# A change to a kernel

A Trainium2 kernel in raw Bass. Each change is traced through the code before it is run; then its result is given, and at the end why.

## The inputs

From the reference program:

~~~python
D_MODEL = 1024
BATCH = 1
SEQ = 256
DEPTH = 1
MLSTM_HEADS = 4
MLSTM_WIDTH = D_MODEL
MLSTM_HEAD_DIM = MLSTM_WIDTH // MLSTM_HEADS
MLSTM_CHUNK = 64
CONV_WIDTH = 4
ATTN_PATTERNS = ((128, 1), (512, 4), (2048, 16))
ATTN_GROUP_HEADS = 4
ATTN_HEAD_DIM = 128
ATTN_HEADS = ATTN_GROUP_HEADS * len(ATTN_PATTERNS)
ATTN_WIDTH = ATTN_HEADS * ATTN_HEAD_DIM
ATTN_OUT_WIDTH = ATTN_GROUP_HEADS * ATTN_HEAD_DIM
ATTN_BLOCK = 128
ALIBI_MAX_BIAS = 8.0
N_EXPERTS = 16
N_EXPERT_GROUPS = 4
EXPERTS_PER_GROUP = N_EXPERTS // N_EXPERT_GROUPS
TOP_K = 2
D_FF_EXPERT = 512
IN_SPLITS = (MLSTM_WIDTH, MLSTM_WIDTH, MLSTM_WIDTH, MLSTM_WIDTH, 2 * MLSTM_HEADS,
             ATTN_WIDTH, ATTN_WIDTH, ATTN_WIDTH, D_MODEL, D_MODEL)
IN_COLS = sum(IN_SPLITS)
EPS = 1e-6
kernel_name = "hybrid_mlstm_dilated_alibi_moe_block"
_drawn_inputs = setup_inputs
def setup_inputs(seed: int = 0) -> dict:
    key = jax.random.key(seed)
    ks = jax.random.split(key, 24)
    nrm = lambda k, shape, s: jax.random.normal(k, shape, jnp.float32) * s
    D, H = D_MODEL, MLSTM_HEADS
    i_b = nrm(ks[5], (DEPTH, H), 0.1)
    f_b = jnp.linspace(3.0, 6.0, H, dtype=jnp.float32)[None, :] + nrm(ks[6], (DEPTH, H), 0.1)
    return {
        "x": nrm(ks[0], (BATCH, SEQ, D), 1.0),
        "c": nrm(ks[1], (BATCH, D), 1.0),
        "ada_w": nrm(ks[2], (DEPTH, D, 6 * D), 0.5 * D ** -0.5),
        "ada_b": nrm(ks[3], (DEPTH, 6 * D), 0.02),
        "w_in": nrm(ks[4], (DEPTH, D, IN_COLS), D ** -0.5),
        "mlstm_conv": nrm(ks[7], (DEPTH, CONV_WIDTH, 2 * MLSTM_WIDTH), CONV_WIDTH ** -0.5),
        "mlstm_gate_b": jnp.concatenate([i_b, f_b], axis=-1),
        "mlstm_norm_g": 1.0 + nrm(ks[8], (DEPTH, MLSTM_WIDTH), 0.02),
        "w_branch_m": nrm(ks[9], (DEPTH, MLSTM_WIDTH, D), MLSTM_WIDTH ** -0.5),
        "w_branch_a": nrm(ks[10], (DEPTH, ATTN_OUT_WIDTH, D), ATTN_OUT_WIDTH ** -0.5),
        "w_out": nrm(ks[11], (DEPTH, D, D), D ** -0.5),
        "router_w": nrm(ks[12], (D, N_EXPERTS), D ** -0.5),
        "router_b": nrm(ks[13], (N_EXPERTS,), 0.01),
        "w_gate_e": nrm(ks[14], (DEPTH, N_EXPERTS, D, D_FF_EXPERT), D ** -0.5),
        "w_up_e": nrm(ks[15], (DEPTH, N_EXPERTS, D, D_FF_EXPERT), D ** -0.5),
        "w_down_e": nrm(ks[16], (DEPTH, N_EXPERTS, D_FF_EXPERT, D), D_FF_EXPERT ** -0.5),
        "norm_mix_g": 1.0 + nrm(ks[17], (DEPTH, D), 0.02),
        "norm_ffn_g": 1.0 + nrm(ks[18], (DEPTH, D), 0.02),
        "final_norm_g": 1.0 + nrm(ks[19], (D,), 0.02),
    }
def setup_inputs(seed=0):
    import zlib
    import numpy as np
    out = dict(_drawn_inputs(seed))
    spreads = {}
    factors = {'mlstm_norm_g': 8.0, 'norm_mix_g': 5.663, 'norm_ffn_g': 2.811, 'final_norm_g': 2.838}
    for name, (base, spread) in spreads.items():
        noise = np.random.default_rng([zlib.crc32(name.encode()), seed]).standard_normal(out[name].shape)
        drawn = base * np.exp(spread * noise) if base else spread * noise
        out[name] = __import__('jax').numpy.asarray(drawn.astype(out[name].dtype))
    for name, factor in factors.items():
        out[name] = (out[name] * factor).astype(out[name].dtype)
    return out
~~~

## The kernel

This version passes the check below. Parts that the changes do not touch are left out, as marked.

~~~python
import math
from contextlib import ExitStack
import concourse.bass as bass
from concourse import mybir
ALU = mybir.AluOpType
ACT = mybir.ActivationFunctionType
F32 = mybir.dt.float32
F32R = mybir.dt.float32r
I32 = mybir.dt.int32
AX_X = mybir.AxisListType.X
P = 128
D = 1024
KT = D // P
T = 256
TT = T // P
NB = 512
KB = 4
EPS = 1e-6
NEG = -1e30
MH, MD = 4, 256
AH, AD, AG = 12, 128, 3
AM = AH // AG
PATTERNS = ((128, 1), (512, 4), (2048, 16))
NE, FF = 16, 512
GROUPS, PER = 4, 4
SLOTS = 64
VISITS = T // SLOTS
RAW, RING = 4, 3
IF_AT = 4 * D
IF_N = 2 * MH
IN_GROUPS = (
    [("qk", c, True) for c in range(0, 2 * D, NB)]
    + [("vm", c, False) for c in range(2 * D, 3 * D, NB)]
    + [("qa", c, True) for c in range(IF_AT + IF_N, IF_AT + IF_N + 1536, NB)]
    + [("ka", c, True) for c in range(IF_AT + IF_N + 1536, IF_AT + IF_N + 3072, NB)]
    + [("va", c, False) for c in range(IF_AT + IF_N + 3072, IF_AT + IF_N + 4608, NB)]
    + [("o", c, False) for c in range(3 * D, 4 * D, NB)]
    + [("gm", c, True) for c in range(IF_AT + IF_N + 4608, IF_AT + IF_N + 4608 + D, NB)]
    + [("ga", c, True) for c in range(IF_AT + IF_N + 4608 + D, IF_AT + IF_N + 4608 + 2 * D, NB)]
)
GROUP_LIST = IN_GROUPS + [("bm", 0, True), ("bm", NB, True), ("ba", 0, True), ("ba", NB, True),
                          ("wo", 0, False), ("wo", NB, False)]
EARLY = 3
BLOCKS = [(_g, _h * KB, _h == 0, _h == 1) for _h in range(2) for _g in range(EARLY)]
for _g, (_kind, _c, _cm) in list(enumerate(GROUP_LIST))[EARLY:]:
    _halves = 1 if _kind == "ba" else 2
    for _h in range(_halves):
        BLOCKS.append((_g, _h * KB, _h == 0, _h == _halves - 1))
LAST_BLOCK = {g: b for b, (g, _, _, end) in enumerate(BLOCKS) if end}
NBLK = len(BLOCKS)
BLK_IN = 2 * len(IN_GROUPS)
AHEAD = RING - 1
CONV_AT = {3: (0, 0), 4: (0, 1), 5: (1, 0), 6: (1, 1), 7: (2, 0), 8: (3, 0), 9: (3, 1), 10: (2, 1)}
GATES_AT, CUMSUM_AT, GATE_T_AT, GATE_BACK_AT = 9, 11, 12, 13
SCORE_M_AT = [14 + 2 * h for h in range(MH)]
VALUE_M_AT = [15 + 2 * h for h in range(MH)]
M_SCALE_AT = 22
MASKS_AT = 24
SCORE_A_AT = [28, 31, 34, 37]
TURN_A_AT = [30, 33, 36, 39]
VALUE_A_AT = [31, 34, 37, 40]
M_OUT_AT = 35
M_TURN_AT = [BLK_IN - 2, BLK_IN - 1]
FFN_COL_AT, SHIFT_LOGIT_AT = (42, 43), 44
BCAST_AT = {45: 0, 46: 3}
ADA_FIRST = 8
ADA_REST = 16
ADA_PE = (0,)
ADA_DVE = (1, 4, 5, 2, 3, 6, 7)
ADA_AT = {s: ADA_FIRST + i for i, s in enumerate([12, 13, 14, 15, 17, 18, 19, 21, 22, 23, 25, 26, 27, 30, 33, 36])}
STREAM = ([("ada", a) for a in (0, 1, 4, 5)] + [("w", 0), ("w", 1), ("ada", 2), ("ada", 3), ("w", 2)]
          + [("ada", 6), ("ada", 7), ("w", 3)])
for _s in range(2, NBLK):
    if _s + AHEAD < NBLK:
        STREAM.append(("w", _s + AHEAD))
    if _s in ADA_AT:
        STREAM.append(("ada", ADA_AT[_s]))
POS = {item: n for n, item in enumerate(STREAM)}
CHUNKS = 8
PAIR_CHUNKS = (("gate", 0), ("up", 0), ("gate", 1), ("up", 1), ("down", 0), ("down", 1))
BODY = 8
def build(nc, A, out):
    with ExitStack() as ctx:
        base = (nc.sbuf_base + 63) // 64 * 64
        ctx.enter_context(nc.sbuf_tensor("arena", [P, (nc.sbuf_usable_end - base) // 4 - 32], F32))
        K = 1024
        def at(name, kib, shape, dt=F32):
            return nc.alloc_sbuf_tensor_at(name, shape, dt, offset=base + int(kib * K))
        small_at = [192 * K]
        def small(name, shape, dt=F32):
            n = 4
            for s in shape[1:]:
                n *= s
            t = nc.alloc_sbuf_tensor_at(name, shape, dt, offset=base + small_at[0])
            small_at[0] += (n + 31) // 32 * 32
            assert base + small_at[0] <= nc.sbuf_usable_end - 256, (name, small_at[0])
            return t
        def sem(name):
            return ctx.enter_context(nc.semaphore(name))
        raw = [at(f"raw{i}", 8 * i, [P, KB, NB]) for i in range(RAW)]
        hi = [at(f"hi{i}", 32 + 8 * i, [P, KB, NB], F32R) for i in range(RING)]
        lo = [at(f"lo{i}", 56 + 8 * i, [P, KB, NB], F32R) for i in range(RING)]
        u_hi = at("u_hi", 80, [P, KT, T], F32R)
        u_lo = at("u_lo", 88, [P, KT, T], F32R)
# ... lines 105 to 156 left out
        w_m = turned[:, 0, :]
        p_m = turned[:, 1, :]
        dist_i = turned[:, 2, 0:T].bitcast(I32)
        dist_m = turned[:, 0, 0:T].bitcast(I32)
        vec = small("vec", [P, 104])
        rows = turned[:, 1, 0:P]
        cs = small("cs", [P, KT])
        st = small("st", [P, 40])
        chan = small("chan", [P, 3, KT])
        w_if = small("w_if", [P, KT, IF_N])
        wif = small("wif", [P, KT, 2 * IF_N], F32R)
        gate_b = small("gate_b", [P, IF_N])
        gm = small("gm", [P, 12, TT, MH])
        neg_row = h_m[0:MH, 0, 0:T]
        run_row = small("run_row", [MH, T])
        am = small("am", [P, 8])
        rw = small("rw", [P, KT, NE])
        rb = small("rb", [P, NE])
        ffn_col = small("ffn_col", [P, 2, KT])
        logit_shift = small("logit_shift", [P, NE])
        w_pair = small("w_pair", [P, TT, 2])
        many = small("many", [P, 2])
        many_i = small("many_i", [P, 2], I32)
        ps = [ctx.enter_context(nc.psum_tensor(f"ps{i}", [P, 512], F32)) for i in range(8)]
        x_loaded, c_loaded, rows_loaded, small_loaded, bias_loaded = (sem(n) for n in (
            "x_loaded", "c_loaded", "rows_loaded", "small_loaded", "bias_loaded"))
        raw_loaded = [sem(f"raw_loaded{i}") for i in range(RAW)]
        ada_done, ada_turned = sem("ada_done"), sem("ada_turned")
        hi_ready, lo_ready, block_done = sem("hi_ready"), sem("lo_ready"), sem("block_done")
        evac_act, evac_dve = sem("evac_act"), sem("evac_dve")
        consts_ready, acc_zero = sem("consts_ready"), sem("acc_zero")
        pool_step, act_step, dve_step = sem("pool_step"), sem("act_step"), sem("dve_step")
        pe_side, act_side, dve_side = sem("pe_side"), sem("act_side"), sem("dve_side")
        qk_ready = sem("qk_ready")
        x_again, fin_loaded = sem("x_again"), sem("fin_loaded")
        ring_loaded = [sem(f"ring_loaded{i}") for i in range(CHUNKS)]
        onehot_ready, slots_turned, gathered, xe_ready, scat_ready = (sem(n) for n in (
            "onehot_ready", "slots_turned", "gathered", "xe_ready", "scat_ready"))
        gate_up_half = sem("gate_up_half")
        gate_up_done, sg_ready, he_ready, he_turned, he_t_ready, down_done, y_ready = (sem(n) for n in (
            "gate_up_done", "sg_ready", "he_ready", "he_turned", "he_t_ready", "down_done", "y_ready"))
        moe_done, out_ready, stored = (sem(n) for n in ("moe_done", "out_ready", "stored"))
        order = {"pe": [], "act": [], "dve": []}
        def plan():
            pe, act, dve = order["pe"], order["act"], order["dve"]
            pe += ["x_t", "vec_t", "mod_col0"]
            act += ["c_silu", "x_ss", "x_sqrt", "x_up", "u_hi0"]
            dve += ["x_var", "x_norm", "vec", "chan0", "u_f32_0", "u_lo0"]
            for s in range(NBLK):
                if s == 0:
                    dve += ["chan1", "u_f32_1"]
                if s == 1:
                    act += ["u_hi1", "wif_hi"]; dve += ["u_lo1", "wif_lo"]
                if s == EARLY - 1:
                    pe.append("mod_col1")
                if s in CONV_AT:
                    act.append(f"conv{s}")
                if s == GATES_AT:
                    pe.append("gates"); dve.append("gate_abs"); act += ["gate_exp", "gate_ln"]
# ... lines 216 to 270 left out
        made = {"pe": 0, "act": 0, "dve": 0}
        def after(eng, *events):
            for e in events:
                engine, count = where[e]
                eng.wait_ge(side_sem[engine], count)
        def event(ins, name):
            engine, count = where[name]
            made[engine] += 1
            assert made[engine] == count, (name, made[engine], count)
            ins.then_inc(side_sem[engine], 1)
        def stepper(eng, s):
            count = [0]
            def step(ins):
                count[0] += 1
                ins.then_inc(s, 1)
                eng.wait_ge(s, count[0])
            return step
        conv_order = [g for g, half in CONV_AT.values() if half == 1]
        def evac_engine(g):
            return "dve" if GROUP_LIST[g][0] in ("qk", "bm", "ba", "wo") else "act"
        def banks_of(g):
            n = g if g < EARLY else (g - EARLY) % 2
            return 2 * n, 2 * n + 1
        def evacuated(eng, g):
            e = evac_engine(g)
            groups = [x for x in range(len(GROUP_LIST)) if evac_engine(x) == e]
            if e == "dve":
                groups = conv_order + groups[len(conv_order):]
            eng.wait_ge(evac_dve if e == "dve" else evac_act, groups.index(g) + 1)
        def raw_here(eng, item):
            n = POS[item]
            eng.wait_ge(raw_loaded[n % RAW], 16 * (n // RAW + 1))
            return raw[n % RAW]
        def used_up(eng, item):
            kind, n = item
            if kind == "w":
                eng.wait_ge(lo_ready, n + 1)
            elif n in ADA_PE:
                eng.wait_ge(ada_turned, ADA_PE.index(n) + 1)
            else:
                eng.wait_ge(ada_done, ada_count(n))
        def ada_count(a):
            return ADA_DVE.index(a) + 1 if a < ADA_FIRST else a + 1 - len(ADA_PE)
        def block_source(item):
            kind, n = item
            if kind == "ada":
                c, h = n // 2, n % 2
                return A["ada_w"][0].rearrange("(p k) n -> p k n", k=KT)[:, KB * h:KB * (h + 1), c * NB:(c + 1) * NB]
            g, k0, _, _ = BLOCKS[n]
            name, c, _ = GROUP_LIST[g]
            w = {"bm": "w_branch_m", "ba": "w_branch_a", "wo": "w_out"}.get(name, "w_in")
            return A[w][0].rearrange("(k p) n -> p k n", p=P)[:, k0:k0 + KB, c:c + NB]
        def hm_bank(h, k):
            return ps[(0, 1, 4, 5)[2 * h + k // 2]][:, (k % 2) * T:(k % 2 + 1) * T]
        m_i, m_f, m_abs, m_lf, m_cum, m_ng, m_g, m_floor, m_den, m_ss, m_rec, m_tmp = range(12)
        block = ctx.enter_context(nc.Block())
        @block.sync
        def _(sp):
            sp.dma_start(cs[:], A["c"].rearrange("b (p k) -> (b p) k", k=KT)).then_inc(c_loaded, 16)
            sp.dma_start(x_in[:], A["x"][0].rearrange("(t p) n -> p t n", p=P)).then_inc(x_loaded, 16)
            for n, item in enumerate(STREAM):
                if n >= RAW:
                    used_up(sp, STREAM[n - RAW])
                sp.dma_start(raw[n % RAW][:], block_source(item)).then_inc(raw_loaded[n % RAW], 16)
                if item == ("w", EARLY + 1):
                    sp.wait_ge(acc_zero, 1)
                    sp.dma_start(mod[0:1, :, :], A["ada_b"][0:1, 2 * D:6 * D].rearrange("a (m n) -> a m n", m=4)
                                 ).then_inc(bias_loaded, 16)
                if item == ("w", BLK_IN + 4):
                    after(sp, "hm_t1")
                    sp.dma_start(x_res[:], A["x"][0].rearrange("(t p) n -> p t n", p=P)).then_inc(x_again, 16)
            matrices = {"gate": A["w_gate_e"][0], "up": A["w_up_e"][0], "down": A["w_down_e"][0]}
            per_pair = len(PAIR_CHUNKS)
            def load_half(c, h):
                matrix, m = PAIR_CHUNKS[c % per_pair]
                w = matrices[matrix][(2 * (c // per_pair) + m) % NE].rearrange("(k p) n -> p k n", p=P)
                k = w.shape[1] // 2
                dst = ring[c % CHUNKS][:].rearrange("p (k n) -> p k n", k=2 * k)
                sp.dma_start(dst[:, h * k:(h + 1) * k, :], w[:, h * k:(h + 1) * k, :]).then_inc(ring_loaded[c % CHUNKS], 16)
            def load_chunk(c):
                load_half(c, 0)
                load_half(c, 1)
            def refill(v, js):
                for j in js:
                    matrix, m = PAIR_CHUNKS[j % per_pair]
                    n = NE * v + (2 * (j // per_pair) + m + 1)
                    if matrix == "down":
                        sp.wait_ge(down_done, n)
                        load_chunk(CHUNKS + j)
                    elif matrix == "gate":
                        for h, used in enumerate((gate_up_half, gate_up_done)):
                            sp.wait_ge(used, n)
                            load_half(CHUNKS + j, h)
                            load_half(CHUNKS + j + 1, h)
            sp.wait_ge(block_done, BLK_IN + 4)
            load_chunk(0)
            load_chunk(1)
            after(sp, "y_lo1")
            load_chunk(2)
            for n in range(2):
                used_up(sp, STREAM[-1])
                load_chunk(3 + n)
            sp.wait_ge(block_done, NBLK)
            for c in range(5, CHUNKS):
                load_chunk(c)
            after(sp, "x1_1_t1")
            sp.dma_start(fin_g[:], A["final_norm_g"].rearrange("(a n) -> a n", a=1).broadcast_to([P, D])).then_inc(fin_loaded, 16)
            per_visit = 3 * NE
            refill(0, range(per_visit - CHUNKS))
            after(sp, "many")
            again = sp.value_load(many_i[0:1, 0:1], min_val=0, max_val=1)
            with sp.If(again == 1):
                refill(0, range(per_visit - CHUNKS, per_visit))
                with sp.Fori(1, VISITS - 1) as v:
                    refill(v, range(per_visit))
                refill(VISITS - 1, range(per_visit - CHUNKS))
            for t in range(TT):
                sp.wait_ge(out_ready, t + 1)
                sp.dma_start(out[0, t * P:(t + 1) * P, :], scratch[:, t, :]).then_inc(stored, 16)
            sp.wait_ge(stored, 16 * TT)
        @block.gpsimd
        def _(pool):
            step = stepper(pool, pool_step)
            step(nc.gpsimd.memset(ones[:], 1.0))
            step(nc.gpsimd.memset(neg_tri[:], 0.0))
            nc.gpsimd.affine_select(out=ident[:], in_=neg_tri[:], compare_op=ALU.not_equal, fill=1.0, base=0,
                                    pattern=[[-1, P]], channel_multiplier=1).then_inc(consts_ready, 1)
            nc.gpsimd.affine_select(out=tri_le[:], in_=ones[:], compare_op=ALU.is_ge, fill=0.0, base=0,
                                    pattern=[[1, P]], channel_multiplier=-1).then_inc(consts_ready, 1)
            pool.wait_ge(consts_ready, 2)
            nc.gpsimd.affine_select(out=neg_tri[:], in_=neg_tri[:], compare_op=ALU.is_ge, fill=NEG, base=0,
                                    pattern=[[1, P]], channel_multiplier=-1).then_inc(consts_ready, 1)
            nc.gpsimd.iota(dist_i, pattern=[[-1, T]], base=P, channel_multiplier=1).then_inc(consts_ready, 1)
            nc.gpsimd.memset(mod[:], 0.0).then_inc(acc_zero, 1)
            after(pool, "a_prob3")
            nc.gpsimd.iota(slot_id, pattern=[[1, SLOTS]], base=0, channel_multiplier=0,
                           allow_small_or_imprecise_dtypes=True).then_inc(consts_ready, 1)
            nc.gpsimd.affine_select(out=tri_lt, in_=ones[:], compare_op=ALU.is_ge, fill=0.0, base=-1,
                                    pattern=[[1, P]], channel_multiplier=-1).then_inc(consts_ready, 1)
        @block.scalar
        def _(act):
            A_ = nc.scalar.activation
            step = stepper(act, act_step)
            def split_hi(b):
                src = raw_here(act, ("w", b))
                if b >= RING:
                    act.wait_ge(block_done, b - RING + 1)
                nc.scalar.copy(hi[b % RING][:], src[:]).then_inc(hi_ready, 1)
            act.dma_start(rows[0:64, :], A["mlstm_conv"][0].rearrange("j (c p) -> (j c) p", p=P)).then_inc(rows_loaded, 16)
            act.dma_start(rows[64:72, :], A["norm_mix_g"][0].rearrange("(c p) -> c p", p=P)).then_inc(rows_loaded, 16)
            act.dma_start(rows[72:80, :], A["mlstm_norm_g"][0].rearrange("(c p) -> c p", p=P)).then_inc(rows_loaded, 16)
            act.dma_start(rows[80:96, :], A["ada_b"][0, 0:2 * D].rearrange("(c p) -> c p", p=P)).then_inc(rows_loaded, 16)
            act.dma_start(rows[96:104, :], A["norm_ffn_g"][0].rearrange("(c p) -> c p", p=P)).then_inc(rows_loaded, 16)
            act.wait_ge(c_loaded, 16)
            event(A_(cs[:], cs[:], ACT.Silu), "c_silu")
            act.wait_ge(x_loaded, 16)
            step(A_(h_m[:, 0, :], x_in[:, 0, :], ACT.Square, accum_out=st[:, 0:1]))
            event(A_(h_m[:, 0, :], x_in[:, 1, :], ACT.Square, accum_out=st[:, 1:2]), "x_ss")
            after(act, "x_var")
            event(A_(st[:, 4:6], st[:, 2:4], ACT.Sqrt), "x_sqrt")
            act.dma_start(w_if[:], A["w_in"][0].rearrange("(k p) n -> p k n", p=P)[:, :, IF_AT:IF_AT + IF_N]).then_inc(small_loaded, 16)
            act.dma_start(gate_b[:], A["mlstm_gate_b"][0:1, :].broadcast_to([P, IF_N])).then_inc(small_loaded, 16)
            act.dma_start(rw[:], A["router_w"].rearrange("(k p) n -> p k n", p=P)).then_inc(small_loaded, 16)
            act.dma_start(rb[:], A["router_b"].rearrange("(a n) -> a n", a=1).broadcast_to([P, NE])).then_inc(small_loaded, 16)
            after(act, "x_t")
            for n in range(4):
                ins = nc.scalar.copy(x_t[:, 2 * n:2 * n + 2, :], ps[4 + n][:].rearrange("p (c t) -> p c t", c=2))
            event(ins, "x_up")
            def u_split_hi(j):
                after(act, "x_up", f"chan{j}")
                for k in range(KB * j, KB * (j + 1)):
                    ins = A_(u_hi[:, k, :], x_t[:, k, :], ACT.Identity, scale=chan[:, 2, k:k + 1], bias=chan[:, 0, k:k + 1])
                event(ins, f"u_hi{j}")
            split_hi(0)
            u_split_hi(0)
            split_hi(1)
            for s in range(NBLK):
                if s + AHEAD < NBLK:
                    split_hi(s + AHEAD)
                if s == 1:
# ... lines 451 to 453 left out
                if s in CONV_AT:
# ... lines 455 to 459 left out
                    event(ins, f"conv{s}")
                if s - 1 in CONV_AT and CONV_AT[s - 1][1] == 1:
                    gq = CONV_AT[s - 1][0]
                    evacuated(act, gq)
                    A_(qk_m[:, 4 * gq:4 * gq + 4, :], qk_m[:, 4 * gq:4 * gq + 4, :], ACT.Silu).then_inc(qk_ready, 1)
                g, _, _, end = BLOCKS[s]
                kind, _, _ = GROUP_LIST[g]
                if end and evac_engine(g) == "act":
                    act.wait_ge(block_done, s + 1)
                    first = min(x for x, (n, _, _) in enumerate(GROUP_LIST) if n == kind)
                    j = g - first
                    banks = banks_of(g)
                    func = ACT.Sigmoid if kind in ("o", "gm", "ga") else ACT.Copy
                    if kind == "o" and j == 0:
                        after(act, "m_val3")
                    if kind == "gm" and j == 0:
                        after(act, "m_val3")
                    if kind == "qa" and j == 0:
                        after(act, "u_lo1")
                    dst = {"vm": v_m, "va": v_a, "o": sig_o, "qa": q_a, "ka": k_a, "gm": sig_gm, "ga": sig_ga}[kind]
                    for n, bank in enumerate(banks):
                        if kind in ("vm", "va", "o"):
                            view, src = dst[:, n, j * NB:(j + 1) * NB], ps[bank][:]
                        else:
                            view = dst[:, 4 * j + 2 * n:4 * j + 2 * n + 2, :]
                            src = ps[bank][:].rearrange("p (c t) -> p c t", c=2)
# ... lines 486 to 559 left out
            for t in range(TT):
                after(act, f"x1_1_t{t}", *(("x1_ss0",) if t == 0 else ("x1_ss1_t0",)))
                event(A_(squares[:], x_res[:, t, NB:D], ACT.Square, accum_out=st[:, 10 + t:11 + t]), f"x1_ss1_t{t}")
                after(act, f"x1_turn1_t{t}")
# ... lines 564 to 585 left out
                for s in range(2):
                    act.wait_ge(gate_up_done, n + (s + 1))
                    rows_s, rows_g = slice(64 * s, 64 * s + 64), slice(64 * (1 - s), 64 * (1 - s) + 64)
                    A_(sg[rows_s, :], ps[4 + s][rows_g, :], ACT.Silu).then_inc(sg_ready, 1)
                for s in range(2):
                    act.wait_ge(he_turned, n + (s + 1))
                    nc.scalar.copy(he_t[:, s], ps[6 - s][:, 0:FF // P * SLOTS].rearrange("p (k s) -> p k s", k=FF // P)
                                   ).then_inc(he_t_ready, 1)
            with act.Fori(0, NE // BODY) as i:
                for q in range(BODY // 2):
                    work_pair(i, q)
            after(act, "many")
            again = act.value_load(many_i[0:1, 0:1], min_val=0, max_val=1)
            with act.If(again == 1):
                with act.Fori(NE // BODY, VISITS * NE // BODY) as i:
                    for q in range(BODY // 2):
                        work_pair(i, q)
            A_(st[:, 31:32], st[:, 2:3], ACT.Sqrt)
            for t in range(TT):
                after(act, f"x2_t{t}")
                event(A_(x_hat[:, t, :], x_res[:, t, :], ACT.Square, accum_out=st[:, 16 + t:17 + t]), f"x2_ss{t}")
                after(act, f"x2_var{t}")
                event(A_(st[:, 20 + t:21 + t], st[:, 18 + t:19 + t], ACT.Sqrt), f"x2_sqrt{t}")
        @block.vector
        def _(dve):
            V = nc.vector
            step = stepper(dve, dve_step)
            ramp = rt[:, 15, 0, :]
            def split_lo(b):
                dve.wait_ge(hi_ready, b + 1)
                src = raw[POS[("w", b)] % RAW]
                V.tensor_tensor(lo[b % RING][:], src[:], hi[b % RING][:].bitcast(F32), ALU.subtract
                                ).then_inc(lo_ready, 1)
            def ada(a):
                src = raw_here(dve, ("ada", a))
                fresh = a < ADA_FIRST and (a % 2 == 0 or a - 1 in ADA_PE)
                if a % 2 and not fresh:
                    dve.wait_ge(ada_done, ada_count(a - 1))
                if a == ADA_FIRST:
                    dve.wait_ge(bias_loaded, 16)
                col = (a // 2) * NB
                dst = acc_a[:, col:col + NB] if a < ADA_FIRST else (
                    mod[:, (col - 2 * D) // D, (col % D):(col % D) + NB])
                for k in range(KB):
                    kk = KB * (a % 2) + k
                    if fresh and k == 0:
                        ins = V.tensor_scalar(dst, src[:, k, :], cs[:, kk:kk + 1], None, ALU.mult)
                    else:
                        ins = V.scalar_tensor_tensor(out=dst, in0=src[:, k, :], scalar=cs[:, kk:kk + 1], in1=dst,
                                                     op0=ALU.mult, op1=ALU.add)
                    if k < KB - 1:
                        step(ins)
                    else:
                        ins.then_inc(ada_done, 1)
            def inv_rms(ss, var, name):
                event(V.tensor_scalar(var, ss, 1.0 / D, EPS, ALU.mult, ALU.add), name)
            after(dve, "x_ss")
            inv_rms(st[:, 0:2], st[:, 2:4], "x_var")
            after(dve, "x_sqrt")
# ... lines 645 to 665 left out
            def u_split_lo(j):
                after(dve, f"u_f32_{j}", f"u_hi{j}")
                half = slice(KB * j, KB * (j + 1))
                event(V.tensor_tensor(u_lo[:, half, :], u_f32[:, half, :], u_hi[:, half, :].bitcast(F32), ALU.subtract),
                      f"u_lo{j}")
            ada(1)
            ada(4)
            ada(5)
            modulate(0, 1)
            split_lo(0)
            u_split_lo(0)
            split_lo(1)
            ada(2)
            ada(3)
            for s in range(NBLK):
                if s + AHEAD < NBLK and s != 1:
                    split_lo(s + AHEAD)
                if s == 0:
                    ada(6)
                    ada(7)
                    split_lo(EARLY)
                    modulate(1, 7)
                if s == 1:
                    u_split_lo(1)
                    after(dve, "wif_hi")
                    event(V.tensor_tensor(wif[:, :, IF_N:2 * IF_N], w_if[:], wif[:, :, 0:IF_N].bitcast(F32), ALU.subtract),
                          "wif_lo")
                if s in CONV_AT:
# ... lines 694 to 708 left out
                banks = banks_of(g)
                if end and kind in ("bm", "ba", "wo") and s < NBLK - 1:
                    dve.wait_ge(block_done, s + 1)
                if end and kind == "bm":
                    j = col // NB
                    for n, bank in enumerate(banks):
                        view = sig_gm[:, 4 * j + 2 * n:4 * j + 2 * n + 2, :]
                        ins = V.tensor_tensor(view, ps[bank][:].rearrange("p (c t) -> p c t", c=2), view, ALU.mult)
                    ins.then_inc(evac_dve, 1)
                if end and kind == "ba":
                    j = col // NB
                    for n, bank in enumerate(banks):
# ... lines 721 to 726 left out
                    after(dve, f"y_hi{j}")
                    event(V.tensor_tensor(y_lo[:, half, :], sig_gm[:, half, :], y_hi[:, half, :].bitcast(F32), ALU.subtract),
                          f"y_lo{j}")
                if end and kind == "wo":
                    j = col // NB
                    if j == 0:
# ... lines 733 to 748 left out
                        event(V.memset(zeros[:], 0.0), "zero")
                    else:
                        for t in range(TT):
                            if t == 0:
                                after(dve, "wo_t0")
                            else:
                                dve.wait_ge(block_done, s + 1)
                            ins = V.tensor_tensor(scratch[:, t, col:col + NB], ps[banks[t]][:], mod[:, 0, col:col + NB], ALU.mult)
                            if t == 0:
                                step(ins)
                            else:
                                ins.then_inc(evac_dve, 1)
                                evacuated(dve, g)
# ... lines 762 to 777 left out
                if s == GATES_AT:
# ... lines 779 to 792 left out
                    event(V.scalar_tensor_tensor(out=gm[:, m_lf], in0=gm[:, m_f], scalar=0.0, in1=gm[:, m_abs],
                                                 op0=ALU.min, op1=ALU.subtract), "lf")
                if s == CUMSUM_AT:
                    after(dve, "cumsum")
                    step(V.tensor_copy(gm[:, m_cum], ps[6][:, 0:TT * MH].rearrange("p (t h) -> p t h", t=TT)))
                    step(V.tensor_tensor(gm[:, m_g], gm[:, m_i], gm[:, m_cum], ALU.subtract))
                    event(V.tensor_scalar(gm[:, m_ng], gm[:, m_g], -1.0, None, ALU.mult), "neg_g")
                if s == GATE_T_AT:
# ... lines 801 to 803 left out
                if s == GATE_BACK_AT:
                    after(dve, "gate_back")
                    event(V.tensor_tensor(gm[:, m_tmp], ps[6][:, 0:TT * MH].rearrange("p (t h) -> p t h", t=TT),
                                          gm[:, m_cum], ALU.subtract), "m_neg")
                if s in SCORE_M_AT:
                    h = SCORE_M_AT.index(s)
# ... lines 810 to 830 left out
                if s in SCORE_A_AT:
# ... lines 832 to 835 left out
                    for n in range(AG):
# ... lines 837 to 840 left out
                        V.scalar_tensor_tensor(out=prob[:, n * P:(n + 1) * P], in0=ps[4][:, n * P:(n + 1) * P],
                                               scalar=AD ** -0.5, in1=bias_a[:, P:T], op0=ALU.mult, op1=ALU.add)
                        src = ps[5][:, n * T:(n + 1) * T] if n < 2 else ps[6][:, 0:T]
                        step(V.scalar_tensor_tensor(out=prob[:, 384 + n * T:384 + (n + 1) * T], in0=src,
                                                    scalar=AD ** -0.5, in1=bias_a[:], op0=ALU.mult, op1=ALU.add))
# ... lines 846 to 859 left out
                if s in M_TURN_AT:
                    h = M_TURN_AT.index(s)
                    after(dve, f"hm_hi{h}")
                    for k in range(KB):
                        kk = KB * h + k
                        ins = V.scalar_tensor_tensor(out=hm_lo[:, kk, :], in0=hm_bank(h, k), scalar=vec[:, 72 + kk:73 + kk],
                                                     in1=hm_hi[:, kk, :].bitcast(F32), op0=ALU.mult, op1=ALU.subtract)
                    event(ins, f"hm_lo{h}")
                if s == M_TURN_AT[1]:
                    after(dve, "ha_hi")
                    event(V.tensor_tensor(ha_lo[:], ha_f32[:], ha_hi[:].bitcast(F32), ALU.subtract), "ha_lo")
                if s == FFN_COL_AT[1]:
                    after(dve, "ffn_col")
# ... lines 873 to 906 left out
            def one_hot_first(src3, best, key, dst3, width):
                step(V.tensor_reduce(best, src3, AX_X, ALU.max))
                for t in range(TT):
                    ins = V.scalar_tensor_tensor(out=key[:, t, :], in0=src3[:, t, :], scalar=best[:, t:t + 1],
                                                 in1=ramp[:, 0:width], op0=ALU.is_equal, op1=ALU.mult)
                step(ins)
                step(V.tensor_reduce(best, key, AX_X, ALU.max))
                for t in range(TT):
                    ins = V.tensor_scalar(dst3[:, t, :], key[:, t, :], best[:, t:t + 1], None, ALU.is_equal)
                step(ins)
# ... lines 917 to 920 left out
            one_hot_first(gs3, best, key4, ing, GROUPS)
            step(V.tensor_scalar(ing, ing, 1.0, -NEG, ALU.subtract, ALU.mult))
            for t in range(TT):
                ins = V.tensor_tensor(rt[:, IN, t, :].rearrange("p (g j) -> p g j", g=GROUPS),
# ... lines 925 to 950 left out
            def build_onehot(p):
                V.tensor_copy(w_pair[:], comb_tab[:, :, bass.ds(2 * p, 2)])
                for t in range(TT):
                    for s in range(2):
                        ins = V.tensor_scalar(onehot[:, t, s * SLOTS:(s + 1) * SLOTS], slot_id,
                                              slot_tab[:, t, bass.ds(2 * p + s, 1)], None, ALU.is_equal)
                ins.then_inc(onehot_ready, 1)
            def evacuate_slots(p, side):
                dve.wait_ge(slots_turned, p + 1)
                V.tensor_copy(scat[side][:], ps[6][:, 0:T + 2]).then_inc(scat_ready, 1)
            def weigh(n, s, side):
                dve.wait_ge(sg_ready, n + (s + 1))
                rows_s = slice(64 * s, 64 * s + 64)
                V.scalar_tensor_tensor(out=he[rows_s, :], in0=ps[4 + s][rows_s, :], scalar=scat[side][rows_s, T + s:T + s + 1],
                                       in1=sg[rows_s, :], op0=ALU.mult, op1=ALU.mult).then_inc(he_ready, 1)
            def work_pair(i, q):
# ... lines 967 to 972 left out
                for s in range(2):
                    dve.wait_ge(down_done, n + (s + 1))
                    for h in range(2):
                        ins = V.tensor_copy(y_e[64 * s:64 * s + 64, h * NB:(h + 1) * NB],
                                            ps[7 if s == 0 else 4][64 * h:64 * h + 64, :])
                    ins.then_inc(y_ready, 1)
            dve.wait_ge(consts_ready, 6)
# ... lines 980 to 1006 left out
        def _(pe):
            mm, tr = nc.tensor.matmul, nc.tensor.transpose
            pe.wait_ge(consts_ready, 2)
            def ada_pe(a):
                src = raw_here(pe, ("ada", a))
                for c in range(KB):
                    n = (a // 2) * KB + c
                    for k in range(KB):
                        kk = KB * (a % 2) + k
                        ins = mm(ps[1][:, n:n + 1], src[:, k, c * P:(c + 1) * P], cs[:, kk:kk + 1],
                                 start=(a == 0 and c == 0 and k == 0), stop=False, skip_group_check=True)
                ins.then_inc(ada_turned, 1)
            def mod_columns(j, m, bank):
                pe.wait_ge(ada_done, ada_count((1, 5, 3, 7)[2 * j + m]))
                for c in range(KB):
                    n = KT * m + KB * j + c
                    ins = mm(ps[bank][:, n:n + 1], acc_a[:, n * P:(n + 1) * P], ones[:, 0:1],
                             start=(j == 1 and m == 0 and c == 0), stop=True, skip_group_check=True)
                if m == 1:
                    event(ins, f"mod_col{j}")
            after(pe, "c_silu")
            ada_pe(0)
            after(pe, "x_norm")
            for k in range(KT):
                for t in range(TT):
                    ins = tr(ps[4 + k // 2][:, (k % 2) * T + t * P:(k % 2) * T + (t + 1) * P],
                             x_in[:, t, k * P:(k + 1) * P], ident[:])
            event(ins, "x_t")
            pe.wait_ge(rows_loaded, 80)
            event(tr(ps[0][:, 0:104], rows[0:104, :], ident[0:104, 0:104]), "vec_t")
            mod_columns(0, 0, 1)
            mod_columns(0, 1, 1)
            for s, (g, k0, first, end) in enumerate(BLOCKS):
                kind, _, channel_major = GROUP_LIST[g]
                if s == 0:
                    after(pe, "u_lo0", "x_up")
                if s == EARLY:
                    after(pe, "u_lo1")
                if first and g >= EARLY:
                    evacuated(pe, g - EARLY if g < EARLY + 2 else g - 2)
                if g == 21:
                    after(pe, f"hm_lo{k0 // KB}")
                if g == 23:
                    after(pe, "ha_lo")
                if g == 25:
                    after(pe, f"y_lo{k0 // KB}")
                x_hi, x_lo = {"bm": (hm_hi, hm_lo), "ba": (ha_hi, ha_lo), "wo": (y_hi, y_lo)}.get(kind, (u_hi, u_lo))
                pe.wait_ge(lo_ready, s + 1)
                w_hi, w_lo = hi[s % RING], lo[s % RING]
                banks = banks_of(g)
                if channel_major:
                    for c in range(4):
                        dst = ps[banks[c // 2]][:, (c % 2) * T:(c % 2 + 1) * T]
                        cols = slice(c * P, (c + 1) * P)
                        for k in range(KB):
                            for n, (w, x) in enumerate(((w_hi, x_hi), (w_hi, x_lo), (w_lo, x_hi))):
                                ins = mm(dst, w[:, k, cols], x[:, k0 + k, :],
                                         start=(first and c % 2 == 0 and k == 0 and n == 0),
                                         stop=(end and k == KB - 1 and n == 2), skip_group_check=True)
                else:
                    for t in range(TT):
                        rows_t = slice(t * P, (t + 1) * P)
                        for k in range(KB):
                            for n, (w, x) in enumerate(((w_hi, x_hi), (w_hi, x_lo), (w_lo, x_hi))):
                                ins = mm(ps[banks[t]][:], x[:, k0 + k, rows_t], w[:, k, :],
                                         start=(first and k == 0 and n == 0), stop=(end and k == KB - 1 and n == 2))
                        if s == NBLK - 1 and t == 0:
                            event(ins, "wo_t0")
                ins.then_inc(block_done, 1)
                if s == EARLY - 2:
                    mod_columns(1, 0, 7)
                if s == EARLY - 1:
                    mod_columns(1, 1, 7)
                if s in (GATES_AT - 1, GATES_AT):
                    after(pe, "wif_lo")
                    t = s - (GATES_AT - 1)
                    at_t = t * 2 * IF_N
# ... lines 1084 to 1105 left out
                if s in SCORE_M_AT:
                    h = SCORE_M_AT.index(s)
                    if h == 0:
                        pe.wait_ge(qk_ready, 4)
                        after(pe, "m_neg")
                        evacuated(pe, 2)
                    else:
                        after(pe, f"m_p{h - 1}")
                    mm(ps[4][:, 0:T], ident[0:MH, h:h + 1].broadcast_to([MH, P]), run_row[:], start=True, stop=True)
# ... lines 1115 to 1120 left out
                if s in VALUE_M_AT:
                    h = VALUE_M_AT.index(s)
                    after(pe, f"m_p{h}")
                    if h == 0:
                        evacuated(pe, 5)
                    else:
                        after(pe, f"m_num{h - 1}")
                    for t, parts in ((0, ((0, 0),)), (1, ((P, 0), (2 * P, 1)))):
# ... lines 1129 to 1143 left out
                if s in VALUE_A_AT:
                    h = VALUE_A_AT.index(s)
                    after(pe, f"a_turned{h}")
                    if h:
                        after(pe, f"a_out{h - 1}")
                    else:
                        evacuated(pe, 14)
                        after(pe, "m_num3")
# ... lines 1152 to 1157 left out
                if s in SCORE_A_AT:
                    h = SCORE_A_AT.index(s)
                    if h == 0:
                        evacuated(pe, 11)
                        after(pe, "m_p3", "masks")
                    else:
                        after(pe, f"a_turned{h - 1}")
                    for n in range(AG):
                        head = n * AM + h
                        mm(ps[4][:, n * P:(n + 1) * P], q_a[:, head, 0:P], k_a[:, head, 0:P], start=True, stop=True)
                        dst = ps[5][:, n * T:(n + 1) * T] if n < 2 else ps[6][:, 0:T]
                        ins = mm(dst, q_a[:, head, P:T], k_a[:, head, :], start=True, stop=True)
                    event(ins, f"a_score{h}")
                if s in M_TURN_AT:
                    h = M_TURN_AT.index(s)
                    if h == 0:
                        after(pe, "h_m")
                        evacuated(pe, 19)
                    else:
                        after(pe, "a_turned3")
                    for k in range(KB):
# ... lines 1179 to 1197 left out
                if s in BCAST_AT:
                    i = BCAST_AT[s]
                    after(pe, *(("hm_lo1",) if i == 0 else ("logit_shift",)))
                    for n in range(2):
                        ins = mm(ps[4 + 2 * (i % 2) + n][:], ones[:], mod[:, i, n * NB:(n + 1) * NB], start=True, stop=True)
# ... lines 1203 to 1209 left out
            def logits(t, h):
                for k in range(KB):
                    ins = mm(ps[0][:, t * NE:(t + 1) * NE], x_res_t[h][:, k, t * P:(t + 1) * P], rw_scaled[:, KB * h + k, :],
                             start=(t == 0 and h == 0 and k == 0), stop=(h == 1 and k == KB - 1), skip_group_check=True)
                return ins
            evacuated(pe, 25)
            after(pe, "x1_turned0", "mod3")
# ... lines 1217 to 1240 left out
            def turn_slots():
                for t in range(TT):
                    tr(ps[6][:, t * P:(t + 1) * P], onehot[:, t, :], ident[:])
                for t in range(TT):
                    ins = mm(ps[6][:, T:T + 2], onehot[:, t, :], w_pair[:, t, :], start=(t == 0), stop=(t == TT - 1))
                ins.then_inc(slots_turned, 1)
            def gather(j):
                for k in range(KB):
                    for t in range(TT):
                        ins = mm(ps[5 + 2 * j][:, k * P:(k + 1) * P], x_hat[:, t, (KB * j + k) * P:(KB * j + k + 1) * P],
                                 onehot[:, t, :], start=(t == 0), stop=(t == TT - 1))
                ins.then_inc(gathered, 1)
            def scatter(side, t):
                for h in range(2):
                    ins = mm(ps[2 * t + h][:], scat[side][:, t * P:(t + 1) * P], y_e[:, h * NB:(h + 1) * NB],
                             start=False, stop=False, skip_group_check=True)
                return ins
            def chunk(i, q, matrix, m, k):
                c = len(PAIR_CHUNKS) * q + PAIR_CHUNKS.index((matrix, m))
                pe.wait_ge(ring_loaded[c % CHUNKS], 32 * (3 * BODY // CHUNKS) * i + 32 * (c // CHUNKS + 1))
                return ring[c % CHUNKS][:].rearrange("p (k n) -> p k n", k=k)
            def gate_up(i, q, s):
                w_gate, w_up = chunk(i, q, "gate", s, KT), chunk(i, q, "up", s, KT)
                up, gate = ps[4 + s][64 * s:64 * s + 64, :], ps[4 + s][64 * (1 - s):64 * (1 - s) + 64, :]
                for k in range(KT):
                    x = xe_t[:, k, s * SLOTS:(s + 1) * SLOTS]
                    mm(gate, x, w_gate[:, k, :], start=(k == 0), stop=(k == KT - 1))
                    ins = mm(up, x, w_up[:, k, :], start=(k == 0), stop=(k == KT - 1))
                    if k == KT // 2 - 1:
                        ins.then_inc(gate_up_half, 1)
                ins.then_inc(gate_up_done, 1)
            def turn_he(n, s):
                pe.wait_ge(he_ready, n + (s + 1))
                half = slice(64 * s, 64 * s + 64)
                for k in range(FF // P):
                    ins = mm(ps[6 - s][:, k * SLOTS:(k + 1) * SLOTS], he[half, k * P:(k + 1) * P], ident[half, half],
                             start=True, stop=True)
                ins.then_inc(he_turned, 1)
            def down(i, q, n, s):
                pe.wait_ge(he_t_ready, n + (s + 1))
                w_down = chunk(i, q, "down", s, FF // P)
                for k in range(FF // P):
                    for h in range(2):
                        ins = mm(ps[7 if s == 0 else 4][64 * h:64 * h + 64, :], he_t[:, s, k, :], w_down[:, k, h * NB:(h + 1) * NB],
                                 start=(k == 0), stop=(k == FF // P - 1))
                ins.then_inc(down_done, 1)
# ... lines 1287 to 1316 left out
_INS = ["x", "c", "ada_w", "ada_b", "w_in", "mlstm_conv", "mlstm_gate_b", "mlstm_norm_g", "w_branch_m", "w_branch_a",
        "w_out", "router_w", "router_b", "w_gate_e", "w_up_e", "w_down_e", "norm_mix_g", "norm_ffn_g", "final_norm_g"]
_OUTS = [((1, 256, 1024), "float32")]
def kernel(**inputs):
# ... lines 1321 to 1326 left out
    for name in _INS:
        a = _np.ascontiguousarray(inputs[name])
        arrays[f"in_{name}_dram"] = a
        aps[name] = nc.dram_tensor(f"in_{name}_dram", a.shape, _mybir.dt.from_np(a.dtype), kind="ExternalInput").ap()
    shape, dtype = _OUTS[0]
    out = nc.dram_tensor("out_0_dram", shape, _mybir.dt.from_np(_np.dtype(dtype)), kind="ExternalOutput").ap()
    build(nc, aps, out)
    r = _run(nc, [arrays], core_ids=[0])
    return r.results[0]["out_0_dram"]
~~~

## The check

Each version is built for the chip and then run in the instruction-level simulator with its race detector on. The run must end, and the outputs must be finite and agree with the reference within bounds. A version can fail by a data race, a semaphore race, a deadlock, NaN or inf, wrong values, a read of memory that it has not written, or a refusal by the build. The simulator fills memory that was never written with NaN and refuses most reads of bytes that still belong to an earlier tile.

## Change 1, to the kernel above

~~~diff
--- before.py
+++ after.py
@@ -50,6 +50,8 @@
 NBLK = len(BLOCKS)
 BLK_IN = 2 * len(IN_GROUPS)
 AHEAD = RING - 1
+def pool_splits(b):
+    return b % 3 == 2
 CONV_AT = {3: (0, 0), 4: (0, 1), 5: (1, 0), 6: (1, 1), 7: (2, 0), 8: (3, 0), 9: (3, 1), 10: (2, 1)}
 GATES_AT, CUMSUM_AT, GATE_T_AT, GATE_BACK_AT = 9, 11, 12, 13
 SCORE_M_AT = [14 + 2 * h for h in range(MH)]
@@ -183,6 +185,7 @@
         raw_loaded = [sem(f"raw_loaded{i}") for i in range(RAW)]
         ada_done, ada_turned = sem("ada_done"), sem("ada_turned")
         hi_ready, lo_ready, block_done = sem("hi_ready"), sem("lo_ready"), sem("block_done")
+        lo_ready_pool = sem("lo_ready_pool")
         evac_act, evac_dve = sem("evac_act"), sem("evac_dve")
         consts_ready, acc_zero = sem("consts_ready"), sem("acc_zero")
         pool_step, act_step, dve_step = sem("pool_step"), sem("act_step"), sem("dve_step")
@@ -301,10 +304,13 @@
             n = POS[item]
             eng.wait_ge(raw_loaded[n % RAW], 16 * (n // RAW + 1))
             return raw[n % RAW]
+        def low_ready(eng, b):
+            same = sum(pool_splits(x) == pool_splits(b) for x in range(b + 1))
+            eng.wait_ge(lo_ready_pool if pool_splits(b) else lo_ready, same)
         def used_up(eng, item):
             kind, n = item
             if kind == "w":
-                eng.wait_ge(lo_ready, n + 1)
+                low_ready(eng, n)
             elif n in ADA_PE:
                 eng.wait_ge(ada_turned, ADA_PE.index(n) + 1)
             else:
@@ -402,11 +408,21 @@
                                     pattern=[[1, P]], channel_multiplier=-1).then_inc(consts_ready, 1)
             nc.gpsimd.iota(dist_i, pattern=[[-1, T]], base=P, channel_multiplier=1).then_inc(consts_ready, 1)
             nc.gpsimd.memset(mod[:], 0.0).then_inc(acc_zero, 1)
+            def split_lo(b):
+                pool.wait_ge(hi_ready, b + 1)
+                nc.gpsimd.tensor_tensor(lo[b % RING][:], raw[POS[("w", b)] % RAW][:], hi[b % RING][:].bitcast(F32),
+                                        ALU.subtract).then_inc(lo_ready_pool, 1)
+            for b in range(BLK_IN):
+                if pool_splits(b):
+                    split_lo(b)
             after(pool, "a_prob3")
             nc.gpsimd.iota(slot_id, pattern=[[1, SLOTS]], base=0, channel_multiplier=0,
                            allow_small_or_imprecise_dtypes=True).then_inc(consts_ready, 1)
             nc.gpsimd.affine_select(out=tri_lt, in_=ones[:], compare_op=ALU.is_ge, fill=0.0, base=-1,
                                     pattern=[[1, P]], channel_multiplier=-1).then_inc(consts_ready, 1)
+            for b in range(BLK_IN, NBLK):
+                if pool_splits(b):
+                    split_lo(b)
         @block.scalar
         def _(act):
             A_ = nc.scalar.activation
@@ -612,6 +628,8 @@
             step = stepper(dve, dve_step)
             ramp = rt[:, 15, 0, :]
             def split_lo(b):
+                if pool_splits(b):
+                    return
                 dve.wait_ge(hi_ready, b + 1)
                 src = raw[POS[("w", b)] % RAW]
                 V.tensor_tensor(lo[b % RING][:], src[:], hi[b % RING][:].bitcast(F32), ALU.subtract
@@ -1051,7 +1069,7 @@
                 if g == 25:
                     after(pe, f"y_lo{k0 // KB}")
                 x_hi, x_lo = {"bm": (hm_hi, hm_lo), "ba": (ha_hi, ha_lo), "wo": (y_hi, y_lo)}.get(kind, (u_hi, u_lo))
-                pe.wait_ge(lo_ready, s + 1)
+                low_ready(pe, s)
                 w_hi, w_lo = hi[s % RING], lo[s % RING]
                 banks = banks_of(g)
                 if channel_major:
~~~

### Trace

1. Hunks in order.
 - `pool_splits(b)`: true for b = 2, 5, 8, ...; with `RING` = 3 this is always slot `lo[2]`/`hi[2]`.
 - New semaphore `lo_ready_pool`.
 - `low_ready(eng, b)` counts blocks of the same class up to b; `used_up` now calls it for "w" items and guards `raw`.
 - The gpsimd queue gets `split_lo` for blocks below `BLK_IN` before `after(pool, "a_prob3")`, and for the rest at the end. It reads `raw` and `hi[2]` and writes `lo[2]`.
 - The vector `split_lo` returns early for those blocks.
 - PE waits by `low_ready(pe, s)` instead of `lo_ready >= s + 1`.

2. Sizes. `IN_GROUPS` holds 4+2+3+3+3+2+2+2 = 21 groups, so `BLK_IN` = 42. `GROUP_LIST` has 27 groups, the two "ba" groups have one block each, so `NBLK` = 54 - 2 = 52. Pool blocks are 2, 5, ..., 50, which is 17; the vector engine keeps 35. The first pool loop covers 2..41 (14 blocks), the second covers 44, 47 and 50.

3. Do the counts match? `low_ready(2)` gives same = 1 on `lo_ready_pool`; block 5 gives 2; block 50 gives 17. Block 0 gives 1 on `lo_ready`, block 1 gives 2, block 3 gives 3, block 51 gives 35. Vector order is 0, 1, then at s = 0 block 2 is skipped and `split_lo(EARLY)` does 3, s = 2 does 4. Each semaphore has a single incrementing engine, in ascending block order. Every wait has its own count.

4. Operands. `nc.gpsimd.tensor_tensor` reads fp32 `raw` and a bitcast of `hi`, both SBUF, and writes F32R `lo`, also SBUF. No PSUM operand reaches Pool. The form is the one the vector engine uses. The Trainium skill's GPSIMD reference warns that consecutive Pool instructions are not a barrier between cores. Consecutive splits do not read one another's output, and each core keeps its own partitions.

5. Is `raw` landed when Pool reads it? Pool only has `pool.wait_ge(hi_ready, b + 1)`. The act queue's `split_hi` runs `raw_here(act, ("w", b))` before its copy, and the copy increments `hi_ready`. The chain from DMA to act to Pool holds, and it orders the read of `hi` too.

6. Can `lo[2]` be overwritten while PE reads it? For block 5, act waits `block_done >= 3`, meaning block 2 finished, before writing `hi[2]`; Pool follows `hi_ready >= 6`. For block 50, act waits `block_done >= 48`, so block 47 is finished. In the other direction, act rewrites `hi[2]` for block 5 after block 2, and PE's block 2 waited for Pool's `lo_ready_pool >= 1`, so Pool's read of `hi[2]` is over. Closed by `act.wait_ge(block_done, b - RING + 1)`.

7. Deadlock through Pool's queue? `acc_zero` is incremented before the first split, so the bias load proceeds. The first loop ends with block 41, needing `hi` 41, which needs block 38 done. Nothing printed before that point needs `consts_ready` 5 or 6: the vector engine waits `consts_ready, 6` after its block loop. Then `a_prob3` comes from the vector engine's s = 37 trip (`SCORE_A_AT[3]`). PE block 44 needs the third kind of split, after `a_prob3`, which needs only blocks up to about 37 and small attention steps. No cycle appears.

8. Raw reuse inside the stream. `used_up(sp, STREAM[n - RAW])` names the exact item being replaced. `STREAM` has 12 opening items, then w4..w51 (48) and 16 ada items: 76 items. At n = 75 the wait is on `STREAM[71]` = ("w", 47), a Pool block, through `lo_ready_pool >= 16`. Each slot is therefore guarded by its own reader, for as long as the stream runs. After the stream, w48, w49, w50 and w51 sit in positions 72..75, that is `raw[0]`..`raw[3]`, with no retirement wait yet.

9. What retires those four? After the stream SP runs:
 `for n in range(2): used_up(sp, STREAM[-1]); load_chunk(3 + n)`.
 `STREAM[-1]` is ("w", 51), since the last ada item comes at s = 36. Before the change this was `lo_ready >= 52`, which covered all splits. Now 51 % 3 = 0, so it is `lo_ready >= 35`: the vector engine's splits 48, 49 and 51 are covered, but Pool's split of 50 is not.

10. Does something else order Pool's split 50 before that DMA? SP's earlier waits are `block_done >= 46`, `y_lo1` (vector, at block 47's evacuation) and w47's count of 16 on Pool. Vector split 51 waits `hi_ready >= 52`; act's hi 51 waits `block_done >= 49`, block 48 done. Block 48 needs lo 48, not lo 50. Pool's split 50 waits `hi_ready >= 51` and signals only `lo_ready_pool` 17, which only PE's block 50 awaits. SP's wait on `block_done >= NBLK` (which would imply it) comes only after chunks 3 and 4. No path exists from Pool's read of `raw[74 % 4]` = `raw[2]` (16 to 24 KiB) to the two loads.

11. Do `ring[3]` and `ring[4]` lie on `raw`? The placement is in the left-out lines 105 to 156. A gate chunk is 8 * 512 * 4 = 16 KiB per partition; two make 32 KiB, exactly the size of `raw0`..`raw3`. The only thing `used_up` of the last stream item can protect is `raw`, and chunks 5..7, 48 KiB, wait for the last block, the size of `hi` plus `lo`. The printed waits thus point to chunks 3 and 4 covering `raw`, one of them over `raw[2]`. The address itself is not seen.

12. Remaining places. PE's other reliance on the old `lo_ready` order: bank reuse carries its own `evacuated`, and events have their own `after`. Some sections are partly left out (plan, modulate), so a hidden reliance on the old all-vector count cannot be excluded. The delayed `slot_id` and `tri_lt` writes remain before the vector engine's `consts_ready, 6`.

13. Weighing. In time, Pool's split 50 probably ends while PE works on block 48, so stale or overwritten values are less likely than an unordered pair. A race detector needs only the missing order: Pool reading `raw[2]` for block 50 against the SP load of chunk 3 or 4. This is met on every schedule as an unordered pair, provided the overlay inferred in step 11 holds. No other fault was found. The forecast is a data race.

Verdict before the run: it fails with a data race (chance of passing: 12 in 100).

### Result

The version failed with a data race.

~~~text
RaceCondition: Single-core race (core 0)
WRITE(ring4_88) without proper synchronization with prior op READ(raw2_51) which is Pool instruction #31, but this WRITE is only synchronized with Pool instructions through #30. The current op is SDMA packets on HWDGE queue of SP (qSPDynamicHW) engines 0,1,2,3,4,5,6,7,8,9,10,11,12,13,14,15 (#88 on engine 0).
Prior Instruction I-837 :  PL TensorTensor wait:S[hi_ready]>=51 out=[dt.float32r@lo2_58_set:[[2048, 128], [1, 2048]]] in=[dt.float32@raw2_51_set:[[2048, 128], [1, 2048]], dt.float32@hi2_55_set:[[2048, 128], [1, 2048]]] op=AluOpType.subtract  update:S[lo_ready_pool]++1
Current Instruction I-306 :  SP DMACopy wait:S[lo_ready]>=35 out=[dt.float32@ring4_88_set:[[4096, 128], [1024, 2], [1, 1024]]] in=[dt.float32@in_w_down_e_dram_set:[[1024, 128], [131072, 2], [1, 1024]]] queue=qSPDynamicHW mode=Copy oob_is_err=True cce_op=AluOpType.bypass single_packet=False ant_dge_precooked=True  update:S[ring_loaded4]+=16
~~~

## Trying a fix

Steps 9 and 10 found this fault. I-837 is Pool's split of block 50, reading raw2; I-306 is the first half of load_chunk(4), behind lo_ready>=35 alone. The read needs lo_ready_pool>=17, the retirement count of STREAM[-2], before that load.

~~~diff
--- before.py
+++ after.py
@@ -376,4 +376,5 @@
             for n in range(2):
                 used_up(sp, STREAM[-1])
+                used_up(sp, STREAM[-2])
                 load_chunk(3 + n)
             sp.wait_ge(block_done, NBLK)
~~~

STREAM[-2] is ("w", 50), so SP now waits for Pool's seventeenth split, while lo_ready>=35 covers blocks 48, 49 and 51. Split 50 needs hi 50 and block_done>=48, and its raw load is already issued, so no cycle arises. Chunks 5 to 7 follow the last block, which follows block 50. A reliance on the old count in left-out lines is the remaining risk. A pass is likely. Chance of passing: 90 in 100.

The patched version passed the check.

The pass confirms that the added wait on split 50 closes the race, though the version was not run on a chip. It cures the fault and keeps all 17 Pool splits. Standing before both loads, it also holds chunk 3, and later SP work, behind that split; the message names chunk 4.

## Why change 1 failed

The deciding rule, that a count vouches only for the work that raises it and for what is ordered before that work, comes from the code. Before the change one vector queue made all 52 splits in order, so the last count retired every reader of `raw`. The Trainium skill's DMA page adds that DMA engines do not wait on semaphores; the issuing sequencer does. A chip could overwrite `raw[2]` under a late Pool read; whether timing allows it was not run.

The trace in hindsight. Steps 9 and 10 decided it, and they hold. Recounting 17, 35, 76, position 74 and the `block_done` values 46, 48 and 49 agrees with the code. Step 11 inferred the overlay from sizes because the `ring` placement is left out; the message settles it for `ring4` over `raw2`, and leaves `ring3` open. Step 13's view that block 50's split probably finishes in time is a guess that no run shows. The patched version passed, so the check finds no second fault behind the first.

To carry over. When work counted by one semaphore is divided between two engines, check each wait that used the last item's count to retire all earlier items, since it now covers one engine's share and only what other waits order before that share; here the wait after the loop mattered, while the per-item waits were sound.
